# A change to a kernel

A Trainium2 kernel in raw Bass. Each change is traced through the code before it is run; then its result is given, and at the end why.

## The inputs

From the reference program:

~~~python
D_MODEL = 2048
BATCH = 1
SEQ = 256
DEPTH = 1
BRANCH_W = D_MODEL // 2
N_BRANCH = 3
RW_HEAD = 64
RW_HEADS = BRANCH_W // RW_HEAD
RW_DECAY_RANK = 64
RW_AAA_RANK = 64
RW_LN_EPS = 64e-5
RW_COLS = 4 * BRANCH_W + RW_DECAY_RANK + RW_AAA_RANK
SSD_HEAD = 64
SSD_HEADS = BRANCH_W // SSD_HEAD
SSD_GROUPS = 4
SSD_STATE = 128
SSD_CONV = 4
SSD_CHUNK = 128
SSD_XBC = BRANCH_W + 2 * SSD_GROUPS * SSD_STATE
SSD_COLS = BRANCH_W + SSD_XBC + SSD_HEADS
SSD_NORM_EPS = 1e-5
SC_CONV = 3
SC_COLS = 4 * BRANCH_W
GATE_COLS = N_BRANCH * D_MODEL
IN_COLS = RW_COLS + SSD_COLS + SC_COLS + GATE_COLS
NORM_EPS = 1e-6
kernel_name = "hybrid_rwkv7_mamba2_shortconv_gated_merge"
_drawn_inputs = setup_inputs
def setup_inputs(seed: int = 0) -> dict:
    key = jax.random.key(seed)
    ks = jax.random.split(key, 24)
    f32 = jnp.float32
    nrm = lambda k, shape, s: jax.random.normal(k, shape, f32) * s
    dt0 = jnp.exp(jax.random.uniform(ks[14], (DEPTH, SSD_HEADS), f32) * (np.log(0.1) - np.log(0.001)) + np.log(0.001))
    return {
        'x': nrm(ks[0], (BATCH, SEQ, D_MODEL), 1.0),
        'norm_w': 1.0 + nrm(ks[1], (DEPTH, D_MODEL), 0.05),
        'w_in': nrm(ks[2], (DEPTH, D_MODEL, IN_COLS), D_MODEL ** -0.5),
        'rw_mu': jax.random.uniform(ks[3], (DEPTH, RW_COLS), f32),
        'rw_w0': jax.random.uniform(ks[4], (DEPTH, BRANCH_W), f32, -6.0, 1.0),
        'rw_w2': nrm(ks[5], (DEPTH, RW_DECAY_RANK, BRANCH_W), 0.5 * RW_DECAY_RANK ** -0.5),
        'rw_a0': nrm(ks[6], (DEPTH, BRANCH_W), 0.5),
        'rw_a2': nrm(ks[7], (DEPTH, RW_AAA_RANK, BRANCH_W), 0.5 * RW_AAA_RANK ** -0.5),
        'rw_kk': 0.85 + nrm(ks[8], (DEPTH, BRANCH_W), 0.05),
        'rw_ka': 1.0 + nrm(ks[9], (DEPTH, BRANCH_W), 0.05),
        'rw_rk': nrm(ks[10], (DEPTH, RW_HEADS, RW_HEAD), 0.1),
        'rw_ln_w': 1.0 + nrm(ks[11], (DEPTH, BRANCH_W), 0.05),
        'rw_ln_b': nrm(ks[12], (DEPTH, BRANCH_W), 0.01),
        'ssd_conv_w': nrm(ks[13], (DEPTH, SSD_CONV, SSD_XBC), SSD_CONV ** -0.5),
        'ssd_conv_b': nrm(ks[15], (DEPTH, SSD_XBC), 0.01),
        'ssd_dt_bias': dt0 + jnp.log(-jnp.expm1(-dt0)),
        'ssd_a_log': jnp.log(jax.random.uniform(ks[16], (DEPTH, SSD_HEADS), f32, 1.0, 16.0)),
        'ssd_d': 1.0 + nrm(ks[17], (DEPTH, SSD_HEADS), 0.1),
        'ssd_norm_w': 1.0 + nrm(ks[18], (DEPTH, BRANCH_W), 0.05),
        'sc_conv_w': nrm(ks[19], (DEPTH, SC_CONV, BRANCH_W), SC_CONV ** -0.5),
        'w_branch': nrm(ks[20], (DEPTH, N_BRANCH, BRANCH_W, D_MODEL), BRANCH_W ** -0.5),
        'w_out': nrm(ks[21], (DEPTH, D_MODEL, D_MODEL), D_MODEL ** -0.5),
        'final_norm_w': 1.0 + nrm(ks[22], (D_MODEL,), 0.05),
    }
def setup_inputs(seed=0):
    import zlib
    import numpy as np
    out = dict(_drawn_inputs(seed))
    spreads = {}
    factors = {'rw_w2': 8.0,
     'rw_kk': 28.144,
     'rw_ka': 4.437,
     'rw_ln_w': 5.436,
     'rw_ln_b': 41.175,
     'ssd_conv_b': 8.0,
     'ssd_d': 2.846,
     'ssd_norm_w': 3.939}
    for name, (base, spread) in spreads.items():
        noise = np.random.default_rng([zlib.crc32(name.encode()), seed]).standard_normal(out[name].shape)
        drawn = base * np.exp(spread * noise) if base else spread * noise
        out[name] = __import__('jax').numpy.asarray(drawn.astype(out[name].dtype))
    for name, factor in factors.items():
        out[name] = (out[name] * factor).astype(out[name].dtype)
    return out
~~~

## The kernel

This version passes the check below. Parts that the changes do not touch are left out, as marked.

~~~python
from contextlib import ExitStack
import numpy as np
import concourse.bass as bass
from concourse import mybir
F32 = mybir.dt.float32
F32R = mybir.dt.float32r
ALU = mybir.AluOpType
ACT = mybir.ActivationFunctionType
AX = mybir.AxisListType
P = 128
D = 2048
T = 256
W = 1024
KT = D // P
# ... lines 15 to 23 left out
RING = 4
KC = 4
CW = 256
OW = 512
OUT_BANK = (2, 0, 2, 0)
X_BANK = (4, 5, 6, 7, 0, 1)
BLK = 16
CL = 64
NC = T // CL
CPB = P // CL
# ... lines 34 to 38 left out
PRE = PRE_STRIPS * 4
ITER = 20
LAST = 12
MAIN_END = PRE + 7 * ITER + LAST
GATES = 12
GATE_Q = 8
# ... lines 45 to 53 left out
V_P1 = 18
# ... lines 55 to 57 left out
def build_program(nc, x, norm_w, w_in, rw_mu, rw_w0, rw_w2, rw_a0, rw_a2, rw_kk, rw_ka, rw_rk, rw_ln_w, rw_ln_b,
# ... lines 59 to 61 left out
    with ctx:
        def sb(name, shape, dt=F32):
            return ctx.enter_context(nc.sbuf_tensor(name, shape, dt))
        def sem(name):
            return ctx.enter_context(nc.semaphore(name))
        raw = sb("raw", [P, RING, KC, CW])
        whi = sb("whi", [P, RING, KC, CW], F32R)
        wlo = sb("wlo", [P, RING, KC, CW], F32R)
# ... lines 70 to 72 left out
        hlo = sb("hlo", [P, KT, T], F32R)
        ohi = sb("ohi", [P, CT, T], F32R)
        olo = sb("olo", [P, CT, T], F32R)
        o = sb("o", [P, 2, CT, T])
        xtok = o[:, :, :, :].rearrange("p b j t -> p b (j t)")
        work = sb("work", [P, 4096])
# ... lines 79 to 85 stand in the diff
        def lot(a, n=1):
            return lots[:, a, :] if n == 1 else lots[:, a:a + n, :]
        def flat(a, n):
            return lots[:, a:a + n, :].rearrange("p a t -> p (a t)")
# ... lines 90 to 95 left out
        nm = flat(9, 2).rearrange("p (b c e n) -> p b c e n", b=2, e=2, c=CPB)
# ... lines 97 to 106 left out
        xx = flat(26, 2)
        xx4 = xx.rearrange("p (b a n) -> p b a n", b=2, a=4)
        yz = flat(26, 2).rearrange("p (q n) -> p q n", q=4)
        tx = lot(28).rearrange("p (q w n) -> p q w n", q=4, w=2)
        p1 = lot(29)[:, 0:P].rearrange("p (q n) -> p q n", q=4)
# ... lines 112 to 147 left out
        eps3 = sb("eps3", [P, 3])
        lorat = sb("lorat", [P, 2, P])
        lr = sb("lr", [P, T])
        rowst = sb("rowst", [P, 24])
# ... lines 152 to 159 stand in the diff
        xp = sb("xp", [P, 3 + T])
        scm = sb("scm", [P, NG, 384])
        dtc = sb("dtc", [16, 4])
        acs = sb("acs", [16, T])
        acb = sb("acb", [P, 2, T])
        dat = sb("dat", [P, 2, 2, 16])
        acs_d = nc.dram_tensor("acs_rows", (CT, 2 * T), F32, kind="Internal").ap()
        ps = ctx.enter_context(nc.psum_tensor("ps", [P, 8, 512], F32))
# ... lines 168 to 173 stand in the diff
                (A0, rw_a0.rearrange(by_tile, c=P)), (KK, rw_kk.rearrange(by_tile, c=P)),
                (KA, rw_ka.rearrange(by_tile, c=P)), (RK, rw_rk.rearrange("a (r e) c -> (a r) (e c)", e=2)),
                (LNW, rw_ln_w.rearrange(by_tile, c=P)), (LNB, rw_ln_b.rearrange(by_tile, c=P)),
                (NW, norm_w.rearrange(by_tile, c=P)), (SNW, ssd_norm_w.rearrange(by_tile, c=P)),
                (CVW, ssd_conv_w.rearrange("a k (r c) -> (a k r) c", c=P)),
                (CVB, ssd_conv_b.rearrange(by_tile, c=P)),
                (SCW, sc_conv_w.rearrange("a k (r c) -> (a k r) c", c=P))]
        x_in, prm_in, lora_in, dtp_in, dsk_in = (sem(n) for n in ("x_in", "prm_in", "lora_in", "dtp_in", "dsk_in"))
        first_x_in = [sem(f"first_x_in{b}") for b in range(3)]
# ... lines 183 to 194 stand in the diff
        s = {n: sem(n) for n in names.split()}
        block = ctx.enter_context(nc.Block())
        @block.sync
        def _(sp):
# ... lines 199 to 201 left out
            for h in range(2):
                half = slice(h * 1024, h * 1024 + 1024)
                sp.dma_start(xtok[:, 1, half], x[0, P:2 * P, half]).then_inc(first_x_in[1 + h], 16)
            def slot_free(c):
                sp.wait_ge(lo_done, c - (RING - 1))
            def strip(c, cols, widths=(P, P), first=False, quarters=range(4)):
                for q in quarters:
                    if not first:
                        slot_free(c + q)
                    for at, c0, w in ((0, cols[0], widths[0]), (P, cols[1], widths[1])):
                        src = w_in[0, q * KC * P:(q + 1) * KC * P, bass.ds(c0, w)].rearrange("(k p) c -> p k c", p=P)
                        sp.dma_start(raw[:, q, :, at:at + w], src).then_inc(raw_in[q], 16)
            def block_chunk(c, slot, src):
                slot_free(c)
                for k in (1, 0):
                    sp.dma_start(raw_o[:, slot, k, :], src(k)).then_inc(raw_in[slot], 16)
# ... lines 218 to 227 left out
            sp.wait_ge(s["const_z"], 2)
# ... lines 229 to 237 left out
            def main(j, last):
# ... lines 239 to 242 left out
                for q in range(4):
                    if q % 2 == 0:
                        strip(c + 8, cols, quarters=range(q // 2, q // 2 + 1))
                        sp.wait_ge(s["ad_ok"], j * 2 + q // 2 + 1)
                    sp.dma_start(sol_n[8 * q:8 * q + 8, :, :], ad[:, q, :]).then_inc(s["n_in"], 16)
# ... lines 248 to 251 left out
                sp.wait_ge(s["sol_tr"], j + 1)
                for q in range(2):
                    sp.dma_start(tb[:, q, :, :], sol_2[8 * q:8 * q + 8, :, :, :]).then_inc(s["t_in"], 16)
# ... lines 255 to 264 left out
            for n in range(3):
                br = 2 - n
                base = MAIN_END + n * 4 * GATES
                with sp.Fori(0, 4) as i:
                    for y in range(GATES):
                        def src(k):
                            if y < GATE_Q:
                                return w_in[0, (2 * y + k) * P:(2 * y + k + 1) * P, bass.ds(i * OW + (GATE0 + br * D), OW)]
                            kt = 2 * (y - GATE_Q) + k
# ... lines 274 to 299 left out
        def _(pool):
            gp = nc.gpsimd
# ... lines 302 to 306 left out
            gp.memset(eps3[:, 2:3], 1e-5).then_inc(s["const_z"], 1)
            pool.wait_ge(s["const_z"], 1)
# ... lines 309 to 317 left out
            gp.affine_select(out=h1, in_=h1, compare_op=ALU.is_ge, fill=0.0, base=0,
                             pattern=[[-64, 2], [0, 64]], channel_multiplier=1).then_inc(s["const_z"], 1)
            pool.wait_ge(s["const_z"], 2)
            for m, n in ((mask4[:, 0, :], CPB), (mask4[:, 1, :], CPB), (m16s[:], 8), (m16b, 8)):
                v = m.rearrange("p (b u) -> p b u", b=n)
                gp.affine_select(out=v, in_=v, compare_op=ALU.is_ge, fill=0.0, base=0,
                                 pattern=[[-(P // n), n], [0, P // n]], channel_multiplier=1).then_inc(s["const_b"], 1)
            pool.wait_ge(s["const_b"], 4)
# ... lines 326 to 330 left out
            gp.memset(restart[:].rearrange("p (c u) -> p c u", u=CL)[:, :, 0:1], 0.0).then_inc(s["const_m"], 1)
            def kk_square(j):
                pool.wait_ge(s["kk_ok"], j + 1)
                gp.tensor_tensor(ksq, kk, kk, ALU.mult).then_inc(s["kk_sq"], 1)
            def kk_unit(j):
                pool.wait_ge(s["kk_rin"], j + 1)
                gp.tensor_tensor(kh, kk, krin, ALU.mult).then_inc(s["kh_ok"], 1)
                pool.wait_ge(s["cum"], j + 1)
                gp.tensor_tensor(lp, ls, sga[:, 0, :], ALU.subtract).then_inc(s["cum_prev"], 1)
            def main(j, last):
                pool.wait_ge(s["kh_ok"], j + 1)
                gp.tensor_tensor(bv, kh, sga[:, 1, :], ALU.mult).then_inc(s["bv_ok"], 1)
                pool.wait_ge(tile_out, j * ITER_TILES + PRE_TILES + 6)
                gp.tensor_tensor(scx[:, 2:2 + T], scb[:, 1, :], scb[:, 2, :], ALU.mult).then_inc(s["sc_cx"], 1)
                pool.wait_ge(s["yc_ok"], j + 1)
                gp.tensor_tensor(ysq, yc, yc, ALU.mult).then_inc(s["ysq_ok"], 1)
                if not last:
# ... lines 348 to 356 stand in the diff
                main(j, False)
            main(CT - 1, True)
            pool.wait_ge(s["ob_ok"], CT)
            pool.wait_ge(s["oa_ok"], CT)
            for j in range(CT):
                last = gp.tensor_tensor(sqs[:, j, :], o[:, 1, j, :], o[:, 1, j, :], ALU.mult)
            last.then_inc(s["sq_ok"], 1)
        @block.scalar
        def _(act):
# ... lines 366 to 368 left out
            act.wait_ge(s["const_z"], 1)
            sc.activation(rowst[:, 6:7], eps3[:, 0:1], ACT.Sqrt)
            act.wait_ge(first_x_in[0], 16)
            sc.activation(work[:, 0:D], xtok[:, 0, :], ACT.Square, accum_out=rowst[:, 0:1]).then_inc(s["x_sq"], 1)
            act.wait_ge(s["const_z"], 2)
            act.wait_ge(s["x_sq"], 1)
            sc.activation(rowst[:, 2:3], rowst[:, 0:1], ACT.Sqrt, scale=1.0 / D, bias=eps3[:, 0:1]).then_inc(s["x_rt"], 1)
            for h in range(2):
                act.wait_ge(first_x_in[1 + h], 16)
                sc.activation(work[:, D + h * 1024:D + h * 1024 + 1024], xtok[:, 1, h * 1024:h * 1024 + 1024], ACT.Square,
                              accum_out=rowst[:, 1 + 7 * h:2 + 7 * h]).then_inc(s["x_sq"], 1)
                if h == 0:
                    act.wait_ge(s["x_sq"], 2)
                    sc.activation(rowst[:, 9:10], rowst[:, 1:2], ACT.Identity, scale=1.0 / D, bias=eps3[:, 0:1]
                                  ).then_inc(s["x_sq"], 1)
            act.wait_ge(s["x_sq"], 4)
            sc.activation(rowst[:, 3:4], rowst[:, 8:9], ACT.Sqrt, scale=1.0 / D, bias=rowst[:, 9:10]).then_inc(s["x_rt"], 1)
            def split_hi(c, slot, use, width=CW, first=False):
                act.wait_ge(raw_in[slot], use * 32)
                if not first:
                    act.wait_ge(chunk_used, c - (RING - 1))
                sc.activation(whi[:, slot, :, 0:width], raw[:, slot, :, 0:width], ACT.Copy).then_inc(hi_done, 1)
            split_hi(0, 0, 1, P + 16, first=True)
            act.wait_ge(s["prm_t"], 1)
            sc.activation(prm[:, 0:ROWS0], ps[:, 3, 0:ROWS0], ACT.Copy)
            sc.activation(prm[:, P:P + ROWS1], ps[:, 3, P:P + ROWS1], ACT.Copy).then_inc(s["prm_ok"], 1)
            act.wait_ge(s["prm_ok"], 1)
# ... lines 396 to 409 left out
            for k in range(KT):
                act.wait_ge(s["x_tr"], k + 1)
                sc.activation(hhi[:, k, :], ps[:, X_BANK[k % 6], 0:T], ACT.Copy,
                              scale=prm[:, NW + k:NW + k + 1]).then_inc(s["h_hi"], 1)
                if k in (3, 7, 11):
                    split_hi(1 + k // 4, 1 + k // 4, 1, P + 16, first=True)
            act.wait_ge(s["prm_d"], 1)
# ... lines 417 to 424 left out
            for c in range(PRE):
# ... lines 426 to 434 left out
                if c == 26:
                    act.wait_ge(s["dt_tr"], 1)
                    sc.activation(dat[:].rearrange("p w b h -> p (w b h)"), E[:, 0:64], ACT.Copy).then_inc(s["dat_ok"], 1)
                if c == 4:
                    act.wait_ge(s["const_m"], 1)
                    proj(0, 0, 2, pq[:, 0, 1:1 + T])
                    sc.activation(qq[:, 0, :], ps[:, 2, 0:T], ACT.Copy, scale=omm[:, 32:33]).then_inc(tile_out, 1)
# ... lines 442 to 452 left out
                if c == 24:
                    act.wait_ge(s["ranks_sh"], 1)
                    sc.activation(lr[0:64, :], lshift[0:64, :], ACT.Tanh)
                    sc.activation(lr[64:128, :], lshift[64:128, :], ACT.Copy).then_inc(s["lr_ok"], 1)
# ... lines 457 to 465 left out
            def gate_split(n, i, y):
                base = MAIN_END + n * 4 * GATES
# ... lines 468 to 478 left out
            def main(j, last):
                base = PRE + j * ITER
# ... lines 481 to 484 left out
                for t in range(2 * (LAST + GATES) if last else SLOTS):
# ... lines 486 to 500 left out
                    if t == 26:
                        act.wait_ge(s["shifted"], j * 4 + 4)
                        sc.activation(s2g, sh[:, 3, :], ACT.Tanh, scale=0.5).then_inc(s["g_th"], 1)
                    if t == 4:
                        act.wait_ge(s["tr_kb"], j + 1)
                        sc.activation(kdbd.rearrange("p b w n -> p b (w n)"), ps[:, 6:8, 0:T], ACT.Copy
                                      ).then_inc(s["kdbd_ok"], 1)
                    if t == 6:
# ... lines 509 to 512 left out
                        sc.activation(xx4[:, :, 0:4:3, :].rearrange("p b e n -> p e b n"), by_head(ps[:, 6:8, T + P:2 * T]),
                                      ACT.Copy).then_inc(s["vt_ok"], 1)
                    if t == 8:
                        proj(strip0, 0, BANKS[0], xp[:, 3:3 + T]).then_inc(tile_out, 1)
                        proj(strip0, 1, BANKS[0] + 1, zp[:, 0, :])
                        sc.activation(zp[:, 1, :], ps[:, BANKS[0] + 1, 0:T], ACT.Tanh, scale=0.5).then_inc(tile_out, 1)
# ... lines 519 to 528 left out
                    if t == V_XT + 1:
                        act.wait_ge(s["x_tr2"], j + 1)
                        sc.activation(xst.rearrange("p b n -> p (b n)"), E[:, 0:T], ACT.Copy,
                                      scale=0.5).then_inc(s["xst_ok"], 1)
                    if t == 16:
                        proj(strip0 + 1, 0, BANKS[1], scb[:, 0, :]).then_inc(tile_out, 1)
                        proj(strip0 + 1, 1, BANKS[1] + 1, scb[:, 1, :]).then_inc(tile_out, 1)
                    if t == 15:
                        act.wait_ge(s["sol_tr"], j + 1)
                        for q in range(2, 4):
                            act.dma_start(tb[:, q, :, :], sol_2[8 * q:8 * q + 8, :, :, :]).then_inc(s["t_in"], 16)
                    if t == V_P1 + 1:
                        act.wait_ge(s["xv_mm"], j + 1)
# ... lines 542 to 559 stand in the diff
                        act.wait_ge(s["uw_mm"], j + 1)
                        sc.activation(uw.rearrange("p (e b) n -> p e (b n)", e=2), ps[:, 4:6, 0:T], ACT.Copy).then_inc(s["uw_ok"], 1)
                    if t == 23:
                        proj(strip0 + 2, 0, BANKS[2], scb[:, 2, :]).then_inc(tile_out, 1)
                    if t == V_P1 + 5:
                        act.wait_ge(s["yz_mm"], j + 1)
                        sc.activation(yz.rearrange("p q (c n) -> p c q n", c=CPB),
                                      ps[:, 4:6, 0:T].rearrange("p c (q n) -> p c q n", q=4), ACT.Copy).then_inc(s["yz_ok"], 1)
                    if t == 24:
                        proj(strip0 + 2, 1, BANKS[2] + 1, scb[:, 3, :])
                        sc.activation(scc, ps[:, BANKS[2] + 1, 0:T], ACT.Tanh, scale=0.5).then_inc(tile_out, 1)
                        if t // 2 < nchunks:
                            split(t // 2 + AHEAD)
                    if t == 28:
                        act.wait_ge(s["sc_f"], j + 1)
                        sc.activation(ohi[:, bass.ds(j, 1), :], scf.unsqueeze(1), ACT.Copy).then_inc(s["oc_hi"], 1)
# ... lines 576 to 593 left out
            def split_merged(i):
                act.wait_ge(s["mt"], i + 1)
                src = ps[:, 4 + 2 * (i % 2):6 + 2 * (i % 2), :].rearrange("p a (k t) -> p (a k) t", k=2)
                sc.activation(hhi[:, 4 * i:4 * i + 4, :], src, ACT.Copy).then_inc(s["m_hi"], 1)
            for n in range(3):
                if n > 0:
                    base = MAIN_END + n * 4 * GATES
                    act.wait_ge(s["gn_ok"] if n == 1 else s["oa_ok"], CT)
                    act.wait_ge(chunk_used, base)
                    for half in range(2):
                        r = slice(4 * half, 4 * half + 4)
                        sc.activation(ohi[:, r, :], o[:, 2 - n, r, :], ACT.Copy).then_inc(s["osp_hi"], 1)
# ... lines 606 to 638 left out
            def row_root(b):
                act.wait_ge(s["f_sum"], b + 1)
# ... lines 641 to 644 left out
            act.wait_ge(s["z_ok"], 7)
            sc.activation(z[:, 0, 1024:D], z[:, 0, 1024:D], ACT.Copy, scale=rowst[:, 4:5]).then_inc(s["f_hi"], 1)
# ... lines 647 to 649 left out
            act.wait_ge(s["z_ok"], 8)
            for q in (2, 3):
                part = z[:, 1, q * OW:(q + 1) * OW]
                sc.activation(part, part, ACT.Copy, scale=rowst[:, 5:6]).then_inc(s["f_hi"], 1)
            act.wait_ge(s["f_hi"], 3)
            act.dma_start(out[0, P:2 * P, 3 * OW:D], z[:, 1, 3 * OW:D]).then_inc(s["stored"], 16)
        @block.vector
# ... lines 657 to 663 stand in the diff
                dve.wait_ge(s["x_rs"], b + 1)
                ts(rdiag[:, b, :], ident[:], rowst[:, 4 + b:5 + b], None, ALU.mult).then_inc(s["x_n"], 1)
            dve.wait_ge(s["const_z"], 2)
            token_scale(0)
            dve.wait_ge(s["const_m"], 1)
            for e in range(2):
                i = slice(64 - 64 * e, 128 - 64 * e)
# ... lines 671 to 675 left out
            v.tensor_reduce(par[:].rearrange("p h u -> p (h u)"), m16b.rearrange("p (a n) -> p n a", a=4), AX.X, ALU.add
                            ).then_inc(s["const_o"], 1)
            token_scale(1)
            def split_lo(c, slot, width=CW):
# ... lines 680 to 694 left out
            dve.wait_ge(s["prm_ok"], 1)
            for k in range(KT):
                dve.wait_ge(s["h_hi"], k + 1)
                stt(hlo[:, k, :], ps[:, X_BANK[k % 6], 0:T], prm[:, NW + k:NW + k + 1], hhi[:, k, :].bitcast(F32),
                    ALU.mult, ALU.subtract).then_inc(s["h_lo"], 1)
# ... lines 700 to 704 left out
            ts(dskh[:], dsk[:], 0.5, None, ALU.mult).then_inc(s["prm_d"], 1)
            def shift(j, w):
                dve.wait_ge(tile_out, PRE_TILES + j * ITER_TILES - 3 + ORDER[w])
                stt(sh[:, w, :], pq[:, w, 0:T], prm[:, bass.ds(j + (MU + w * CT), 1)], qq[:, w, :], ALU.mult, ALU.add
                    ).then_inc(s["shifted"], 1)
            def shift_k(j):
                shift(j, 1)
                dve.wait_ge(s["shifted"], j * 4 + 1)
# ... lines 713 to 724 left out
            for c in range(PRE):
# ... lines 726 to 735 left out
                if c == 4:
                    dve.wait_ge(tile_out, 1)
                    stt(lshift, pq[:, 0, 0:T], prm[:, MU + 32:MU + 33], qq[:, 0, :], ALU.mult, ALU.add
                        ).then_inc(s["ranks_sh"], 1)
# ... lines 740 to 772 left out
            def gate_split(n, i, y):
                base = MAIN_END + n * 4 * GATES
# ... lines 775 to 790 left out
            def main(j, last):
                base = PRE + j * ITER
# ... lines 793 to 796 left out
                def scores(b):
                    def high(e):
                        q = 2 * b + e
                        tt(s4[:, q, :], ps[:, 4 + e, :], mask4[:].rearrange("p a t -> p (a t)"), ALU.mult
                           ).then_inc(s["score_ok"], 1)
                    dve.wait_ge(s["score_mm"], j * 4 + 2 * b + 2)
                    tt(adt[:], ps[:, 4:6, 256:384], m16s[:].unsqueeze(1).broadcast_to([P, 2, P]), ALU.mult
                       ).then_inc(s["adt_ok"], 1)
# ... lines 805 to 807 left out
                    dve.wait_ge(s["adt_ok"], j * 2 + b + 1)
                    v.tensor_reduce(ad[:, 2 * b:2 * b + 2, :], adt[:].rearrange("p e (b u) -> p e u b", u=BLK), AX.X, ALU.add
                                    ).then_inc(s["ad_ok"], 1)
                    dve.wait_ge(s["ad_ok"], j * 2 + b + 1)
# ... lines 812 to 814 left out
                def solve_step(k):
# ... lines 816 to 819 left out
                    if k > 1:
                        dve.wait_ge(s["sol_r"], j * 9 + k - 1)
                    tt(prod, n.unsqueeze(2).broadcast_to([32, 2, k, k]), x, ALU.mult).then_inc(s["sol_p"], 1)
                    dve.wait_ge(s["sol_p"], j * 9 + k)
                    v.tensor_reduce(sol_t8[:, :, 33 * r + 1:33 * r + 1 + k], prod, AX.X, ALU.add).then_inc(s["sol_r"], 1)
                def solve_corner(k):
                    a, b = slice(0, 8), slice(8, 16)
                    prod = sol_m[:, 0:512].rearrange("p (r t i) -> p r t i", r=8, i=8)
                    left, right, dst = ((sol_n[:, a, b], sol_t[:, b, b], sol_w[:]) if k == 8 else
                                        (sol_t[:, a, a], sol_w[:], sol_t[:, a, b]))
                    dve.wait_ge(s["sol_r"], j * 9 + k - 1)
                    tt(prod, left.unsqueeze(2).broadcast_to([32, 8, 8, 8]),
                       right.rearrange("p i t -> p t i").unsqueeze(1).broadcast_to([32, 8, 8, 8]), ALU.mult
                       ).then_inc(s["sol_p"], 1)
                    dve.wait_ge(s["sol_p"], j * 9 + k)
                    v.tensor_reduce(dst, prod, AX.X, ALU.add).then_inc(s["sol_r"], 1)
# ... lines 836 to 840 left out
                for t in range(2 * (LAST + GATES) if last else SLOTS):
# ... lines 842 to 869 left out
                    if t == 17:
                        dve.wait_ge(s["t_in"], j * 64 + 64)
                        tt(tx.rearrange("p q w (h u) -> p (q w) h u", h=2),
                           tb[:].rearrange("p q w u -> p (q w) u").unsqueeze(2).broadcast_to([P, 8, 2, BLK]),
                           par[:].unsqueeze(1).broadcast_to([P, 8, 2, BLK]), ALU.mult).then_inc(s["tx_ok"], 1)
# ... lines 875 to 877 left out
                    if t == V_P1 + 1:
                        dve.wait_ge(s["p1_mm"], j + 1)
                        tt(p1, B[:, 0:P].rearrange("p (q n) -> p q n", q=4), id32[:].unsqueeze(1).broadcast_to([P, 4, 32]),
                           ALU.add).then_inc(s["p1_ok"], 1)
                        dve.wait_ge(s["rk_mm"], j + 1)
                        tt(bon, E[:, T:2 * T], sh[:, 2, :], ALU.mult).then_inc(s["bon_ok"], 1)
# ... lines 884 to 894 stand in the diff
                            if b == 1:
                                dve.wait_ge(s["yz_ok"], j + 1)
                            tt(nm[:, b].rearrange("p c e n -> p c (e n)"), ps[:, 4:6, T:T + P] if b else ps[:, 6:8, 0:P],
                               ident[:].unsqueeze(1).broadcast_to([P, CPB, P]), ALU.add).then_inc(s["nm_ok"], 1)
                            if b == 0:
                                for e in range(2):
                                    h = slice(64 * e, 64 * e + 64)
                                    op = ts(st[h, 1, e, :], C[h, T:T + 64], gg[h, 0, CL - 1:CL], None, ALU.mult)
                                op.then_inc(s["state_ok"], 1)
                        for e in range(2):
                            h = slice(64 * e, 64 * e + 64)
                            op = tt(yz[h, e:4:2, :], yz[h, e:4:2, :], kr[h, :, 1, :], ALU.add)
                        op.then_inc(s["z_in"], 1)
                    if t == 27:
                        dve.wait_ge(s["shifted"], j * 4 + 4)
# ... lines 910 to 923 left out
                    if t == 9:
                        dve.wait_ge(s["n_in"], j * 64 + 64)
# ... lines 926 to 931 left out
                    if t == 12:
                        solve_corner(9)
                        dve.wait_ge(s["sol_r"], j * 9 + 9)
                        v.tensor_copy(sol_l, sol_t.rearrange("p s t -> p t s")).then_inc(s["sol_tr"], 1)
# ... lines 936 to 1000 left out
            def split_merged(i):
# ... lines 1002 to 1004 left out
                tt(hlo[:, r, :], src, hhi[:, r, :].bitcast(F32), ALU.subtract).then_inc(s["m_lo"], 1)
# ... lines 1006 to 1036 left out
            def outs(i, tail):
# ... lines 1038 to 1048 left out
                def weighted(b):
                    dve.wait_ge(s["out_ok"], i * 2 + (b + 1))
                    tt(z[:, b, cols], xtok[:, b, cols], fnw[:, cols], ALU.mult).then_inc(s["z_ok"], 1)
                def row_scale(b):
                    dve.wait_ge(s["f_sq"], 7 + b)
                    v.tensor_reduce(rowst[:, b:b + 1], rowst[:, 8 + 4 * b:12 + 4 * b], AX.X, ALU.add).then_inc(s["f_sum"], 1)
# ... lines 1055 to 1069 left out
                dve.wait_ge(s["z_ok"], 7)
# ... lines 1071 to 1075 left out
                dve.wait_ge(s["z_ok"], 8)
                scaled(1, 0)
                scaled(1, 1)
            for i in range(4):
                outs(i, i == 3)
# ... lines 1081 to 1089 stand in the diff
                          start=True, stop=True)
            pe.wait_ge(s["x_n"], 1)
            for k in range(6):
                x_tile(k, 0)
            pe.wait_ge(prm_in, 13 * 16)
            tr(ps[:, 3, 0:ROWS0], prow[0:ROWS0, 0, :], ident[0:ROWS0, 0:ROWS0])
            tr(ps[:, 3, P:P + ROWS1], prow[0:ROWS1, 1, :], ident[0:ROWS1, 0:ROWS1]).then_inc(s["prm_t"], 1)
            pe.wait_ge(s["x_n"], 2)
# ... lines 1098 to 1117 stand in the diff
                    op.then_inc(chunk_used, 1)
            def norm_and_logits(j):
                pe.wait_ge(s["kk_sq"], j + 1)
                mm(B[:, 0:T], head1[:], ksq, start=True, stop=True).then_inc(s["kk_mm"], 1)
                pe.wait_ge(lora_in, j * 32 + 32)
                mm(A[:, 0:T], lorat[0:64, 0, :], lr[0:64, :], start=True, stop=True)
                mm(C[:, 0:T], lorat[64:128, 1, :], lr[64:128, :], start=True, stop=True).then_inc(s["lora_mm"], 1)
            for c in range(PRE):
                strip, q = c // 4, c % 4
                if strip == 0:
                    pe.wait_ge(lo_done, c + 1)
                    for k in range(KC):
                        kt = c * KC + k
                        pe.wait_ge(s["h_lo"], kt + 1)
                        for t, width in ((0, P), (1, 16)):
                            op = triple(ps[0:width, 2 + t, 0:T], slice(t * P, t * P + width), c, k, hhi[:, kt, :], hlo[:, kt, :],
                                        kt == 0, kt == KT - 1)
# ... lines 1135 to 1138 left out
                        if kt + 6 < KT:
                            x_tile(kt + 6, 0)
                            x_tile(kt + 6, 1).then_inc(s["x_tr"], 1)
# ... lines 1142 to 1146 left out
                if c == 22:
                    for g in range(NG):
# ... lines 1149 to 1151 left out
                        mm(ps[:, 4 + g, T:384], bg[:, P:T], cg[:, P:T], start=True, stop=True).then_inc(s["sc_mm"], 1)
                if c == 25:
# ... lines 1154 to 1159 left out
                    pe.wait_ge(s["lr_ok"], 1)
                    pe.wait_ge(s["const_o"], 1)
                    norm_and_logits(0)
            def gate_half(n, i, y, b, first=False):
                c = i * GATES + (MAIN_END + n * 4 * GATES + y)
                slot = (MAIN_END + n * 4 * GATES + y) % RING
# ... lines 1166 to 1182 left out
                dst, r = ps[:, (2 if gate else 0) + b, :], slice(b * P, b * P + P)
                for k in range(2):
                    kt = 2 * q + k
# ... lines 1186 to 1201 left out
            def main(j, last):
                base = PRE + j * ITER
                nt = PRE_TILES + j * ITER_TILES
                free = (nt - 3, nt - 1, nt + 1, nt + 5, nt + 3)
                def score(b):
                    for m, src in ((0, kd), (1, bd)):
                        for e in range(2):
                            r = slice(64 * e, 64 * e + 64)
                            for c in range(CPB):
                                u = slice(CL * c, CL * c + CL)
                                dst = ps[u, 4 + e, :].rearrange("p (m w t) -> p m w t", m=2, w=2)[:, m, :, u]
# ... lines 1213 to 1221 stand in the diff
                            mm(ps[side(f), 4 + c, q * 64:q * 64 + 64], uw[side(c), 2 * (q % 2) + q // 2, side(f)],
                               s4[side(c), q, 3 * P + 64 * c:3 * P + 64 * c + 64], start=q == 0, stop=False, skip_group_check=True)
                def transition(b, bank, col):
                    for e in range(2):
                        for c in range(CPB):
                            for f in range(2):
                                mm(ps[side(f), bank + c, col + e * 64:col + e * 64 + 64], uw[side(c), 2 * e + b, side(f)],
                                   kdbd[side(c), b, 1, side(e)], start=b == 0 and e == 0, stop=False, skip_group_check=True)
                    for e in range(2):
                        for c in range(CPB):
                            op = mm(ps[side(1 - e), bank + c, col + e * 64:col + e * 64 + 64], vt[side(c), b, e, :],
                                    kdbd[side(c), b, 0, side(e)], start=False, stop=True, skip_group_check=True)
                    return op
                for t in range(2 * (LAST + GATES) if last else SLOTS):
                    if last and t // 2 >= LAST:
                        gate_half(0, 0, t // 2 - LAST, t % 2, first=True)
                    else:
# ... lines 1239 to 1258 stand in the diff
                    if t == 3:
                        pe.wait_ge(s["prod_ok"], j + 1)
                        for b in range(2):
                            tr(ps[:, 6 + b, 0:P], kd[:, b * P:(b + 1) * P], ident[:])
# ... lines 1263 to 1265 left out
                    if t == 5:
                        for b in range(2):
                            for w, right in enumerate((centre, ident)):
                                for c in range(CPB):
                                    for e in range(2):
                                        r = side(e)
                                        left = kr[r, b, 0, side(c)] if w else sh[r, 2, b * P + CL * c:b * P + CL * c + CL]
                                        op = mm(ps[side(c ^ e if w else c), 6 + e, T + P * w + 64 * b:T + P * w + 64 * b + 64],
                                                left, right[r, r], start=True, stop=True)
                        op.then_inc(s["tr_vk"], 1)
                        score(1)
                    if t == V_P1:
                        pe.wait_ge(s["rk_ok"], j + 1)
                        pe.wait_ge(s["kdbd_ok"], j + 1)
                        pe.wait_ge(s["vt_ok"], j + 1)
                        pe.wait_ge(s["score_ok"], j * 4 + 4)
                        pe.wait_ge(s["tx_ok"], j + 1)
                        mm(E[:, T:2 * T], head1[:], bon, start=True, stop=True).then_inc(s["rk_mm"], 1)
                        for b in range(2):
                            for c in range(CPB):
                                for e in range(2):
                                    r = side(c)
                                    op = mm(ps[side(c ^ e), 6 + e, b * 64:b * 64 + 64], s4[r, 2 * b + e, r],
                                            vt[r, b, e, :], start=True, stop=True)
                        op.then_inc(s["xv_mm"], 1)
                        for q in range(4):
                            for i in range(4):
                                r = slice(32 * i, 32 * i + 32)
                                op = mm(B[r, 32 * q:32 * q + 32], s4[r, q, 2 * P + 32 * i:2 * P + 32 * i + 32], tx[r, q, 1, :],
                                        start=True, stop=True)
                        op.then_inc(s["p1_mm"], 1)
                    if t == V_P1 + 1:
# ... lines 1298 to 1325 stand in the diff
                        transition(0, 6, 0)
                        for w in (1, 0):
                            for e in range(2):
                                op = mm(ps[side(e), 6, T:T + 64], kdbd[side(0), 0, w, side(e)],
                                        uw[side(0), 2 * e, side(1 - e)] if w else vt[side(0), 0, e, :],
                                        start=False, stop=w == 0, skip_group_check=True)
                        op.then_inc(s["nm_mm"], 1)
                        transition(1, 4, T).then_inc(s["nm_mm"], 1)
                        for q in range(1, 4):
                            outputs(q)
                        for q in range(4):
                            for c in range(CPB):
                                op = mm(ps[side(1 - q % 2), 4 + c, q * 64:q * 64 + 64], vt[side(c), q // 2, q % 2, :],
                                        s4[side(c), q, P + 64 * c:P + 64 * c + 64], start=False, stop=True, skip_group_check=True)
                        op.then_inc(s["yz_mm"], 1)
                    if V_ST <= t < V_ST + NC - 1:
# ... lines 1342 to 1344 left out
                        if c == 1:
                            pe.wait_ge(s["yz_ok"], j + 1)
                            pe.wait_ge(s["nm_ok"], j * 2 + 2)
                        else:
                            pe.wait_ge(s["z_in"], j + 1)
# ... lines 1350 to 1364 left out
                    if t == V_VAR:
                        pe.wait_ge(s["ysq_ok"], j + 1)
                        mm(C[:, 0:T], head1[:], ysq, start=True, stop=True).then_inc(s["var_mm"], 1)
                        pe.wait_ge(s["xst_ok"], j + 1)
                        pe.wait_ge(s["seg_g"], j + 1)
                        for e in range(2):
                            h = slice(64 * e, 64 * e + 64)
                            mm(E[h, T:2 * T], xst[:, 0, h], seg[:, e, 0:T], start=True, stop=False, skip_group_check=True)
                            op = mm(E[h, T + P:2 * T], xst[:, 1, h], seg[:, e, T:384], start=False, stop=True,
                                    skip_group_check=True)
# ... lines 1375 to 1398 left out
            def outs(i):
# ... lines 1400 to 1402 left out
                for y, b in order:
# ... lines 1404 to 1414 left out
                    for k in range(2):
                        kt = 2 * y + k
                        r = slice(b * P, b * P + P)
                        dst = ps[:, OUT_BANK[i] + b, :]
# ... lines 1419 to 1445 left out
~~~

## The check

Each version is built for the chip and then run in the instruction-level simulator with its race detector on. The run must end, and the outputs must be finite and agree with the reference within bounds. A version can fail by a data race, a semaphore race, a deadlock, NaN or inf, wrong values, a read of memory that it has not written, or a refusal by the build. The simulator fills memory that was never written with NaN and refuses most reads of bytes that still belong to an earlier tile.

## Change 1, to the kernel above

~~~diff
--- before.py
+++ after.py
@@ -79,7 +79,6 @@
         merged = work[:, :].rearrange("p (b d) -> p b d", b=2)
         kdbd = work[:, 0:512].rearrange("p (b w n) -> p b w n", b=2, w=2)
         uw = work[:, 1024:1536].rearrange("p (q n) -> p q n", q=4)
-        yy = work[:, 1536:2048]
         s4 = work[:, 2048:4096].rearrange("p (q n) -> p q n", q=4)
         bc = work[:, 0:2048].rearrange("p (j t) -> p j t", j=8)
         lots = sb("lots", [P, 44, T])
@@ -152,8 +151,9 @@
         pq = sb("pq", [P, 4, 1 + T])
         adt = sb("adt", [P, 2, P])
         ad = sb("ad", [P, 4, BLK])
-        t32 = sb("t32", [P, 4, P])
-        uu = sb("uu", [P, 512])
+        t64 = sb("t64", [P, 4, 64])
+        zeros = sb("zeros", [P, 512])
+        t1, g1 = (zeros[:, n * P:(n + 1) * P].rearrange("p (q n) -> p q n", q=4) for n in range(2))
         tb = sb("tb", [P, 4, 2, BLK])
         st = sb("st", [P, NC, 2, 64])
         scx = sb("scx", [P, 2 + T])
@@ -168,6 +168,11 @@
         A, B, C, E = (ps[:, n, :] for n in range(4, 8))
         def side(n):
             return slice(64 * n, 64 * n + 64)
+        def quad(n):
+            return slice(32 * n, 32 * n + 32)
+        def block_at(copy, i, *function):
+            return copy(t64[quad(i), :, 32 * (i % 2):32 * (i % 2) + 32].rearrange("p (e b) n -> p e b n", e=2),
+                        ps[quad(i), 4:6, 0:64].rearrange("p e (b n) -> p e b n", b=2), *function)
         BANKS = (0, 2, 0, 0, 2)
         by_tile = "a (r c) -> (a r) c"
         rows = [(MU, rw_mu.rearrange(by_tile, c=P)), (W0, rw_w0.rearrange(by_tile, c=P)),
@@ -183,12 +188,12 @@
         raw_in = [sem(f"raw_in{n}") for n in range(RING)]
         hi_done, lo_done, chunk_used = sem("hi_done"), sem("lo_done"), sem("chunk_used")
         tile_done, tile_out, y_done = sem("tile_done"), sem("tile_out"), sem("y_done")
-        names = """uu_z f_sum z_ok pad_z const_z const_b const_m const_o prm_t prm_ok prm_d x_sq x_rt x_rs x_n x_tr h_hi h_lo ranks_sh lr_ok
+        names = """zeros_z f_sum z_ok pad_z const_z const_b const_m const_o prm_t prm_ok prm_d x_sq x_rt x_rs x_n x_tr h_hi h_lo ranks_sh lr_ok
             bc_s bc_th bc_ok sc_mm scm_ok dt_v dt_e dt_l dt_ae acs_ok
             dt_tr dat_ok shifted lora_mm tanh_wa sig_wa cum cum_prev exps kk_ok kk_sq kk_mm kk_max kk_rt kk_rin
             kh_ok ka_t k2_ok rk_ok rk_mm bon_ok bv_ok prod_ok tr_vk tr_kb vt_ok kdbd_ok score_mm score_ok adt_ok
-            ad_ok n_in sol_p sol_r sol_tr t_in tx_ok p1_mm p1_ok d_mm t32_ok
-            xv_mm xv_ok u_mm u_ok yx_mm yx_ok uw_mm uw_ok yz_mm yz_ok z_in nm_mm
+            ad_ok n_in sol_p sol_r sol_tr t_in tx_ok p1_mm p1_ok d_mm t1_ok t64_ok
+            xv_mm xv_ok g_mm g_ok h_mm h_ok uw_mm uw_ok yz_mm yz_ok z_in nm_mm
             nm_ok state_mm state_ok y_mm yc_ok ysq_ok var_mm var_rt ln_v g_th oa_ok sc_cx sc_s sc_b sc_f oc_hi oc_ok x_s x_th xs_ok z2_ok x_tr2 xst_ok
             acs_st acb_in seg_ok seg_e seg_g yb_mm ob_d ob_ok sq_ok gn_mm gn_rt gn_r gn_ok osp_hi osp_lo gy_ok
             mg_ok mt m_hi m_lo out_mm out_ok f_sq f_act f_rs f_ok f_hi stored"""
@@ -348,9 +353,7 @@
                     kk_square(j + 1)
                     kk_unit(j + 1)
             pool.wait_ge(s["sc_mm"], NG)
-            for t in (t32[:], yy):
-                last = gp.memset(t, 0.0)
-            last.then_inc(s["pad_z"], 1)
+            gp.memset(t64[:], 0.0).then_inc(s["pad_z"], 1)
             kk_square(0)
             kk_unit(0)
             with gp.Fori(0, CT - 1) as j:
@@ -542,18 +545,23 @@
                         act.wait_ge(s["bon_ok"], j + 1)
                         sc.activation(xx4[:, :, 1:3, :].rearrange("p b e n -> p e b n"),
                                       ps[:, 6:8, 0:P].rearrange("p e (b n) -> p e b n", b=2), ACT.Copy).then_inc(s["xv_ok"], 1)
+                        act.wait_ge(s["d_mm"], j + 1)
+                        for i in (0, 2):
+                            op = sc.activation(t1[quad(i), :, :], A[quad(i), 64:64 + P].rearrange("p (q n) -> p q n", q=4), ACT.Copy)
+                        op.then_inc(s["t1_ok"], 1)
+                        act.wait_ge(s["pad_z"], 1)
+                        for i in (0, 2):
+                            op = block_at(sc.activation, i, ACT.Copy)
+                        op.then_inc(s["t64_ok"], 1)
                     if t == V_P1 + 3:
-                        act.wait_ge(s["u_mm"], j + 1)
-                        for c in range(CPB):
-                            r = slice(64 * c, 64 * c + 32)
-                            op = sc.activation(uu[r, :].rearrange("p (e n) -> p e n", e=2), ps[r, 4:6, 0:T], ACT.Copy)
-                        op.then_inc(s["u_ok"], 1)
+                        act.wait_ge(s["g_mm"], j + 1)
+                        sc.activation(g1.rearrange("p (e b) n -> p e (b n)", e=2), ps[:, 6:8, 0:64], ACT.Copy).then_inc(s["g_ok"], 1)
                     if t == V_P1 + 4:
-                        act.wait_ge(s["yx_mm"], j + 1)
-                        for c in range(CPB):
-                            w = slice(64 * c + 32, 64 * c + 64)
-                            op = sc.activation(yy[w, :].rearrange("p (e n) -> p e n", e=2), ps[w, 6:8, 0:T], ACT.Copy)
-                        op.then_inc(s["yx_ok"], 1)
+                        act.wait_ge(s["h_mm"], j + 1)
+                        for i in (0, 2):
+                            r = slice(32 * i, 32 * i + 32)
+                            op = sc.activation(t64[r, :, 32:64], A[r, 0:P].rearrange("p (q n) -> p q n", q=4), ACT.Copy)
+                        op.then_inc(s["h_ok"], 1)
                         act.wait_ge(s["x_s"], j * 4 + 4)
                         sc.activation(cvt, cv, ACT.Tanh, scale=0.5).then_inc(s["x_th"], 1)
                     if t == V_P1 + 4:
@@ -657,7 +665,7 @@
         def _(dve):
             v = nc.vector
             tt, ts, stt = v.tensor_tensor, v.tensor_scalar, v.scalar_tensor_tensor
-            v.memset(uu[:], 0.0).then_inc(s["uu_z"], 1)
+            v.memset(zeros[:], 0.0).then_inc(s["zeros_z"], 1)
             def token_scale(b):
                 dve.wait_ge(s["x_rt"], b + 1)
                 v.reciprocal(rowst[:, 4 + b:5 + b], rowst[:, 2 + b:3 + b]).then_inc(s["x_rs"], 1)
@@ -884,11 +892,9 @@
                     if t == V_P1 + 1:
                         dve.wait_ge(s["d_mm"], j + 1)
                         dve.wait_ge(s["pad_z"], 1)
-                        for i in range(4):
-                            r = slice(32 * i, 32 * i + 32)
-                            op = v.tensor_copy(t32[r, :, r].rearrange("p (e b) n -> p e b n", e=2),
-                                               ps[r, 4:6, 0:64].rearrange("p e (b n) -> p e b n", b=2))
-                        op.then_inc(s["t32_ok"], 1)
+                        for i in (1, 3):
+                            op = block_at(v.tensor_copy, i)
+                        op.then_inc(s["t64_ok"], 1)
                     if t == V_P1 + 5:
                         for b in range(2):
                             dve.wait_ge(s["nm_mm"], j * 2 + b + 1)
@@ -1081,9 +1087,9 @@
         @block.tensor
         def _(pe):
             mm, tr = nc.tensor.matmul, nc.tensor.transpose
-            pe.wait_ge(s["uu_z"], 1)
+            pe.wait_ge(s["zeros_z"], 1)
             for n in range(4):
-                mm(ps[:, 4 + n % 2, :], uu[:, 0:P], uu[:], start=True, stop=True)
+                mm(ps[:, 4 + n % 2, :], zeros[:, 0:P], zeros[:], start=True, stop=True)
             pe.wait_ge(s["const_z"], 2)
             def x_tile(k, b):
                 return mm(ps[:, X_BANK[k % 6], b * P:(b + 1) * P], xtok[:, b, k * P:(k + 1) * P], rdiag[:, b, :],
@@ -1098,20 +1104,19 @@
             for k in range(6):
                 x_tile(k, 1).then_inc(s["x_tr"], 1)
             pe.wait_ge(s["prm_ok"], 1)
-            def triple(dst, wcol, slot, k, khi, klo, first, last, ready=()):
+            def triple(dst, wcol, slot, k, khi, klo, first, last, ready=lambda: None):
                 a, b = whi[:, slot, k, wcol], wlo[:, slot, k, wcol]
                 mm(dst, a, khi, start=first, stop=False)
                 mm(dst, a, klo, start=False, stop=False)
-                for signal, value in ready:
-                    pe.wait_ge(s[signal], value)
+                ready()
                 return mm(dst, b, khi, start=False, stop=last)
-            def half_chunk(c, slot, q, t, bank, ready=()):
+            def half_chunk(c, slot, q, t, bank, ready=lambda: None):
                 if t == 0:
                     pe.wait_ge(lo_done, c + 1)
                 for k in range(KC):
                     kt = q * KC + k
                     op = triple(ps[:, bank + t, 0:T], slice(t * P, t * P + P), slot, k, hhi[:, kt, :],
-                                hlo[:, kt, :], kt == 0, kt == 4 * KC - 1, ready if k == KC - 1 else ())
+                                hlo[:, kt, :], kt == 0, kt == 4 * KC - 1, ready if k == KC - 1 else lambda: None)
                 if q == 3 and t == 0:
                     op.then_inc(tile_done, 1)
                 if t == 1:
@@ -1213,9 +1218,25 @@
                                 op = mm(dst, src[r, b * P + CL * c:b * P + CL * c + CL], kr[r, b, :, u], start=True, stop=True)
                             if m == 1:
                                 op.then_inc(s["score_mm"], 1)
-                def solved(b, e, h, right, first):
-                    return mm(ps[side(h ^ e), 4 + e, b * P:b * P + P], t32[side(h), 2 * e + b, side(h)], right, start=first,
-                              stop=True, skip_group_check=True)
+                def ready_behind(t):
+                    if t == 5:
+                        pe.wait_ge(s["score_ok"], j * 4 + 2)
+                        pe.wait_ge(s["adt_ok"], j * 2 + 1)
+                        pe.wait_ge(s["shifted"], j * 4 + 3)
+                        pe.wait_ge(s["kdbd_ok"], j + 1)
+                    if t == V_P1 + 1:
+                        pe.wait_ge(s["p1_ok"], j + 1)
+                    if t == V_P1 + 2:
+                        pe.wait_ge(s["t1_ok"], j + 1)
+                        pe.wait_ge(s["xv_ok"], j + 1)
+                    if t == V_P1 + 3:
+                        pe.wait_ge(s["g_ok"], j + 1)
+                        pe.wait_ge(s["t64_ok"], j * 2 + 2)
+                    if t == V_P1 + 4:
+                        pe.wait_ge(s["h_ok"], j + 1)
+                    if t == V_P1 + 5:
+                        pe.wait_ge(s["uw_ok"], j + 1)
+                        pe.wait_ge(s["bon_ok"], j + 1)
                 def outputs(q):
                     for c in range(CPB):
                         for f in range(2):
@@ -1239,20 +1260,7 @@
                         c, a = t // 2, t // 8
                         if t % 8 < 2:
                             pe.wait_ge(tile_out, free[a] + t % 2)
-                        ready = ()
-                        if t == 5:
-                            ready = (("score_ok", j * 4 + 2), ("adt_ok", j * 2 + 1), ("shifted", j * 4 + 3), ("kdbd_ok", j + 1))
-                        elif t == V_P1 + 1:
-                            ready = (("p1_ok", j + 1),)
-                        elif t == V_P1 + 2:
-                            ready = (("t32_ok", j + 1), ("xv_ok", j + 1))
-                        elif t == V_P1 + 3:
-                            ready = (("u_ok", j + 1),)
-                        elif t == V_P1 + 4:
-                            ready = (("yx_ok", j + 1),)
-                        elif t == V_P1 + 5:
-                            ready = (("uw_ok", j + 1), ("bon_ok", j + 1))
-                        half_chunk(base + c, c % RING, c % 4, t % 2, BANKS[a], ready)
+                        half_chunk(base + c, c % RING, c % 4, t % 2, BANKS[a], lambda: ready_behind(t))
                     if t == 33 and not last:
                         pe.wait_ge(s["var_rt"], j + 1)
                         norm_and_logits(j + 1)
@@ -1298,28 +1306,33 @@
                         for q in range(4):
                             b, e = q // 2, q % 2
                             for i in range(4):
-                                r, o = slice(32 * i, 32 * i + 32), slice(32 * (i ^ 2 * e), 32 * (i ^ 2 * e) + 32)
-                                op = mm(ps[o, 4 + e, 32 * b:32 * b + 32], p1[r, q, :], tx[r, q, 0, :], start=True, stop=True)
+                                r, o = quad(i), quad(i ^ 2 * e)
+                                mm(ps[o, 4 + e, 32 * b:32 * b + 32], p1[r, q, :], tx[r, q, 0, :], start=True, stop=True)
+                            for i in (0, 2):
+                                r, x = quad(i), 64 + 32 * (2 * e + b)
+                                op = mm(A[r, x:x + 32], tx[r, q, 0, :], p1[r, q, :], start=True, stop=True)
                         op.then_inc(s["d_mm"], 1)
                     if t == V_P1 + 2:
                         for b in range(2):
+                            for c in range(CPB):
+                                for e in range(2):
+                                    r, o = quad(2 * c), quad(2 * (c ^ e) + 1)
+                                    op = mm(ps[o, 6 + e, 32 * b:32 * b + 32],
+                                            s4[r, 2 * b + e, 2 * P + 64 * c + 32:2 * P + 64 * c + 64], t1[r, 2 * e + b, :],
+                                            start=True, stop=True)
+                        op.then_inc(s["g_mm"], 1)
+                    if t == V_P1 + 3:
+                        for q in range(4):
                             for h in range(2):
-                                for e in range(2):
-                                    op = solved(b, e, h, xx[side(h), (2 * b + e) * P:(2 * b + e) * P + P], b == 0)
-                        op.then_inc(s["u_mm"], 1)
-                    if t == V_P1 + 3:
-                        for b in range(2):
-                            for h in range(2):
-                                for e in range(2):
-                                    op = mm(ps[side(h ^ e), 6 + e, b * P:b * P + P],
-                                            s4[side(h), 2 * b + e, 2 * P + 64 * h:2 * P + 64 * h + 64],
-                                            uu[side(h), (2 * e + b) * P:(2 * e + b) * P + P], start=True, stop=True)
-                        op.then_inc(s["yx_mm"], 1)
+                                r = quad(2 * h + 1)
+                                op = mm(A[quad(2 * h), 32 * q:32 * q + 32], g1[r, q, :], t64[r, q, 32:64], start=True, stop=True)
+                        op.then_inc(s["h_mm"], 1)
                     if t == V_P1 + 4:
                         for b in range(2):
                             for h in range(2):
                                 for e in range(2):
-                                    op = solved(b, e, h, yy[side(h), (2 * e + b) * P:(2 * e + b) * P + P], False)
+                                    op = mm(ps[side(h ^ e), 4 + e, b * P:b * P + P], t64[side(h), 2 * e + b, :],
+                                            xx[side(h), (2 * b + e) * P:(2 * b + e) * P + P], start=True, stop=True)
                         op.then_inc(s["uw_mm"], 1)
                     if t == V_P1 + 5:
                         outputs(0)
~~~

### Trace

1. The diff, hunk by hunk.
   - `yy` (work columns 1536:2048) goes.
   - `t32` and `uu` go. `t64` [P,4,64] and `zeros` [P,512] come, with `t1` and `g1` as columns 0:128 and 128:256 of `zeros`.
   - `quad` and `block_at` are added.
   - Semaphores: `uu_z`, `t32_ok`, `u_mm`, `u_ok`, `yx_mm`, `yx_ok` go. `zeros_z`, `t1_ok`, `t64_ok`, `g_mm`, `g_ok`, `h_mm`, `h_ok` come.
   - Pool: the pad memset covers `t64` only.
   - Scalar: new copies at t = 19, 21, 22 (`V_P1 = 18`).
   - Vector: memset of `zeros`; block copies for quads 1 and 3 only.
   - Tensor: warm-up uses `zeros`; `ready` becomes a callable; extra products go to bank 4 columns 64:192; G goes to banks 6 and 7, H to bank 4, and one product `t64`ᵀ·`xx` to banks 4 and 5.

2. Space and names. Per partition, 2048+2048 bytes leave and 1024+2048 arrive, so SBUF shrinks by 1024. One semaphore is added net; the printed names stay under the 256 on the core, of which some are reserved. `A` is bound before any use. `x` becomes a local in the tensor `main`, assigned right before its use at t = 19. Uses of the removed names in left-out lines cannot be seen.

3. Does `lambda: ready_behind(t)` bind the wrong `t`? `half_chunk` has its own `t`, but the lambda closes over `main`'s loop variable, and it is called inside `triple` before the loop advances. At t = 19 it waits on `p1_ok`, at 23 on `uw_ok` and `bon_ok`. In the last tile t//2 reaches `LAST` at t = 24, so every wait up to 23 is still issued. For k < 3 the callable is the empty lambda.

4. Algebra. The old path, for block (b,e), was u = Dᵀx on the diagonal blocks, y1 = Sᵀu0, w1 += D1ᵀy1. The off-diagonal stationary block must therefore be H = D0·S·D1, since Hᵀ = D1ᵀSᵀD0ᵀ. New: D = p1ᵀ·tx, and the extra product, with `tx` as lhsT and `p1` as rhs, is txᵀ·p1 = Dᵀ, so `t1` = D0ᵀ. G = Sᵀ·t1 = SᵀD0ᵀ. H = Gᵀ·D1 = D0·S·D1. It matches.

5. Indices by hand, q=1 (b=0, e=1), c=0. D for row quads 0 and 1 lands in quads 2 and 3 of bank 5. The transposed product stays in quad 0 at column 64+32·2 = 128, so `t1[quad(0), 2, :]`. G takes `s4[quad(0), 1, 2P+32:2P+64]` with `t1[quad(0), 2, :]` and writes `o = quad(2*(0^1)+1)` = quad 3, bank 7, columns 0:32. The `g1` copy with (e b) puts this at `g1[quad(3), 2]`. H with q=2, h=1 takes `g1[quad(3),2]` and `t64[quad(3),2,32:64]`, where odd i=3 has offset 32. It writes quad 2, columns 64:96 of A, copied to `t64[quad(2),2,32:64]`. Final: h=1, e=1 reads `t64[side(1),2]` with `xx[side(1),...]` and writes side 0, as the old `solved` did. For q=2 (b=1, e=0), c=1: x=96, `t1[quad(2),1]`, G at quad 3 of bank 6 columns 32:64, H into quad 2 columns 32:64. Consistent.

6. Is every byte of `t64` defined at the final product? Even quads: columns 0:32 by the scalar `block_at`, 32:64 by the H copy. Odd quads: columns 32:64 by vector, 0:32 zero from the pool memset and never overwritten. Both block copies wait for `pad_z`. The `g1` copy reads quads 0 and 2 of banks 6 and 7, which G does not write; the `xv_mm` products wrote columns 0:128 there on all sides, so those bytes are finite and unused.

7. Counts. `t64_ok` gets one increment from scalar and one from vector per tile; the wait is `j * 2 + 2`, that is 2, 4, and 16 for j=7. Can a next-tile increment fill it? Either one needs `d_mm` at j+2, which the tensor queue issues only behind this wait. Only the full count is waited for, so which engine comes first is immaterial. `t1_ok`, `g_ok`, `h_ok` rise once per tile.

8. Deadlock. Scalar at t=19 waits `bon_ok` and `d_mm`. Tensor issues `d_mm` at t=19 after chunk 9 and `p1_ok`, which vector gives at its t=19 from `p1_mm` of t=18; the `xv_ok` wait comes later, at tensor t=20. Then `g_mm` (tensor 20) feeds `g_ok` (scalar 21), which feeds tensor 21 behind `ready`; `h_mm` (tensor 21) feeds `h_ok` (scalar 22), which feeds tensor 22; `uw_mm` is awaited by scalar in the printed block after it. The chain always advances. `AHEAD` is not printed; the old code waited at the neighbouring steps for the same tensor slots, and of scalar's waits for tensor slots only the `d_mm` wait at t=19 is new. Chunk 9 must be split by then, and scalar's split at t=18 or earlier handles index 9+`AHEAD`.

9. PSUM overlap between engines. After `d_mm`, scalar reads banks 4 and 5 in quads 0 and 2 while vector reads them in quads 1 and 3. The Trainium skill's PSUM page says different quadrants of a bank may be accessed together. H writes bank 4 quads 0 and 2: `t64_ok` closes both readers, and `t1`'s read precedes scalar's `t64_ok` on one FIFO engine. G writes banks 6 and 7 behind `xv_ok`, which itself stands behind `bon_ok`, so the vector read of E is over. The final product writes banks 4 and 5 behind `h_ok`. Columns 64:192 of A were score output; `score_ok` j*4+4 was awaited at t=18.

10. Two row tiles into one bank and quadrant? D with e=0 writes quadrant i of bank 4 from row i, and the transposed product does the same from row r to r. D with e=1 goes to bank 5. G writes quad 2(c^e)+1 from quad 2c, one row per (bank, quadrant). H: one row per target. The final product: row h to side h^e in bank 4+e, one row per target. None mix concurrently within a group.

11. Accumulation bits. Each of D, G, H and the final product is a single `start=True` matmul, so clearing neighbours' bits harms no sum. `transition(1, 4, T)` uses start=False and depends on `outputs(0)` having cleared banks 4 and 5 on both sides (`start=q==0`); that still runs at t=23. `transition(0, 6, 0)` starts its own group.

12. WAR on SBUF. Scalar rewrites `t1` and `t64` after `d_mm` j+1, so the previous tile's G and final product have completed, since matmuls complete in order. `g1` is rewritten after `g_mm`, later than the previous H. The warm-up read of `zeros` precedes likewise. `xx` is now read at t=22 instead of 20; `yz` shares lots 26 and 27, but is written only after `yz_mm`, which follows that read. Aliases of those lots in left-out lines stay unseen. The `yy` memset over `bc` bytes is gone, which only removes a hazard.

13. Operand legality. Starts are 0, 32, 64, 96; K is 32 or 64; the `block_at` patterns have partition plus three dims; both engines may read PSUM. The H copy overwrites nothing that the same tile still needs.

14. Weighing. No printed line gives a fault. The riskiest new access is H's write to bank 4 beside scalar and vector reads of the same bank; `pe.wait_ge(s["t64_ok"], j * 2 + 2)` closes it. What remains is the longer life of `xx` against unprinted aliases and any unseen leftover name. The forecast is a pass.

Verdict before the run: it passes the check (chance of passing: 88 in 100).

### Result

The version passed the check.

## Why change 1 passed

A near version failed with a data race:

~~~text
PsumBankConflict: PSUM bank conflict (core 0): DVE READ(ps) and the earlier Activation READ(ps) both use PSUM bank 4, partitions 32-63, and nothing orders them: the earlier instruction is Activation instruction #129 and engine DVE is only synchronized with Activation instructions through #127.
Prior Instruction I-1597 : ACT Activation wait:S[d_mm]>=R[Activation_tmp_1447] out=[dt.float32@zeros_set:[[512, 128], [1, 128]]] in=[dt.float32@ps_set+2112:[[4096, 128], [1, 128]], 0, 1, 0] func=ActivationFunctionType.Copy  update:S[t1_ok]++1
[cut]
~~~

From that version to this one:

~~~diff
--- before.py
+++ after.py
@@ -547,5 +547,7 @@
                                       ps[:, 6:8, 0:P].rearrange("p e (b n) -> p e b n", b=2), ACT.Copy).then_inc(s["xv_ok"], 1)
                         act.wait_ge(s["d_mm"], j + 1)
-                        sc.activation(t1.rearrange("p q n -> p (q n)"), A[:, 64:64 + P], ACT.Copy).then_inc(s["t1_ok"], 1)
+                        for i in (0, 2):
+                            op = sc.activation(t1[quad(i), :, :], A[quad(i), 64:64 + P].rearrange("p (q n) -> p q n", q=4), ACT.Copy)
+                        op.then_inc(s["t1_ok"], 1)
                         act.wait_ge(s["pad_z"], 1)
                         for i in (0, 2):
@@ -554,5 +556,5 @@
                     if t == V_P1 + 3:
                         act.wait_ge(s["g_mm"], j + 1)
-                        sc.activation(g1.rearrange("p (e b) n -> p e (b n)", e=2), ps[:, 4:6, 0:64], ACT.Copy).then_inc(s["g_ok"], 1)
+                        sc.activation(g1.rearrange("p (e b) n -> p e (b n)", e=2), ps[:, 6:8, 0:64], ACT.Copy).then_inc(s["g_ok"], 1)
                     if t == V_P1 + 4:
                         act.wait_ge(s["h_mm"], j + 1)
@@ -1227,10 +1229,10 @@
                     if t == V_P1 + 2:
                         pe.wait_ge(s["t1_ok"], j + 1)
-                        pe.wait_ge(s["t64_ok"], j * 2 + 2)
+                        pe.wait_ge(s["xv_ok"], j + 1)
                     if t == V_P1 + 3:
                         pe.wait_ge(s["g_ok"], j + 1)
+                        pe.wait_ge(s["t64_ok"], j * 2 + 2)
                     if t == V_P1 + 4:
                         pe.wait_ge(s["h_ok"], j + 1)
-                        pe.wait_ge(s["xv_ok"], j + 1)
                     if t == V_P1 + 5:
                         pe.wait_ge(s["uw_ok"], j + 1)
@@ -1316,5 +1318,5 @@
                                 for e in range(2):
                                     r, o = quad(2 * c), quad(2 * (c ^ e) + 1)
-                                    op = mm(ps[o, 4 + e, 32 * b:32 * b + 32],
+                                    op = mm(ps[o, 6 + e, 32 * b:32 * b + 32],
                                             s4[r, 2 * b + e, 2 * P + 64 * c + 32:2 * P + 64 * c + 64], t1[r, 2 * e + b, :],
                                             start=True, stop=True)
~~~

The easiest place to break is slot `V_P1 + 1`. Once `d_mm` rises, Activation and DVE both read bank 4 and nothing orders them against each other.

The near version copied `t1` as `A[:, 64:64 + P]`, across all 128 partitions. Its message names that Activation read (bank 4, `ps_set+2112`, partition count 128) against a DVE read in partitions 32-63. The DVE instruction is cut off; it is likely `block_at(v.tensor_copy, i)` with i = 1. The columns may differ: the rule is bank and 32-partition quadrant, which the message applies. The Trainium skill's page on PSUM states it too, with reads against reads included.

Here `for i in (0, 2)` around `t1[quad(i), :, :]` limits Activation to partitions 0-31 and 64-95. Its `block_at` copies use the same two quadrants, while DVE's use `for i in (1, 3)`. Different quadrants of one bank may be read together. Nothing is lost: the transposed products are written only to `A[r, x:x + 32]` for quads 0 and 2, and G reads only `t1[r, ...]` with `r = quad(2 * c)`.

The later writer is held as well: H writes bank 4 only after `pe.wait_ge(s["t64_ok"], j * 2 + 2)`, which needs one increment from each engine. A run on a chip: not run.

The trace in hindsight. The forecast was right. Step 9 decided it: Activation in quads 0 and 2, DVE in quads 1 and 3, which is the difference from the near version that removes the reported conflict. The same diff also moves G and its copy from banks 4 and 5 to banks 6 and 7 and shifts the `t64_ok` and `xv_ok` waits; the message does not concern those lines. Step 14 ranked H's write as the riskiest access; the near version's run shows that the read beside a read was the place that broke, though step 9 had already closed it. Step 8 rested partly on left-out lines: `AHEAD` and the split at slot 18 "or earlier" are not printed. Step 12 left aliases of lots 26 and 27 open, and step 2 left leftover names open. The pass settles those doubts for the simulator only.

To carry over. When two engines evacuate the same PSUM bank after one semaphore, list the 32-partition quadrants each instruction reads, reads against reads included, and check that a copy spans only the quadrants it needs.
